# A change to a kernel

A Trainium2 kernel in Tile. Each change is traced through the code before it is run; then its result is given, and at the end why.

## The inputs

From the reference program:

~~~python
D_MODEL = 1024
BATCH = 1
SEQ = 256
DEPTH = 1
N_HEADS = 8
N_KV_HEADS = 2
HEAD_DIM = 64
WINDOW = 128
BLOCK = 128
ATTN_Q = N_HEADS * HEAD_DIM
ATTN_KV = N_KV_HEADS * HEAD_DIM
N_BUCKETS = 32
MAX_EXACT = N_BUCKETS // 2
MAX_DISTANCE = 128
GM_WIDTH = 512
GM_GROUPS = 4
GM_GROUP_DIM = GM_WIDTH // GM_GROUPS
GM_CHUNK = 128
IN_WIDTH = ATTN_Q + 2 * ATTN_KV + 2 * GM_WIDTH + 2 * D_MODEL
N_GROUPS = 4
EXPERTS_PER_GROUP = 8
N_EXPERTS = N_GROUPS * EXPERTS_PER_GROUP
TOP_K = 2
D_EXPERT = 512
MOE_BLOCK = 128
EPS = 1e-6
NEG = -1e30
DEPTH_2 = 2
CHUNK = 64
CONV_CH = 512
CONV_WIDTH = 3
GLA_HEADS = 4
GLA_DK = 64
GLA_DV = 128
GLA_KW = GLA_HEADS * GLA_DK
GLA_VW = GLA_HEADS * GLA_DV
GATE_RANK = 16
GATE_NORMALIZER = 16.0
GATE_LOG_MIN = -1.0
MIX_WIDTH = CONV_CH + GLA_VW
IN_WIDTH_2 = 3 * CONV_CH + 2 * GLA_KW + 2 * GLA_VW + GATE_RANK
D_FF = 2816
N_EXPERTS_2 = 8
D_FF_EXPERT = 2816
N_DENSE = (DEPTH_2 + 1) // 2
N_MOE = DEPTH_2 // 2
LN_EPS = 1e-5
RMS_EPS = 1e-6
def setup_inputs(seed=0):
    out = dict(first_inputs(seed))
    for name, value in second_inputs(seed + 1).items():
        if name != "x":
            out[name + "_2"] = value
    return out
def setup_inputs(seed=0):
    import zlib
    import numpy as np
    out = dict(_drawn_inputs(seed))
    spreads = {}
    factors = {'sinks': 4.456,
     'gm_ln_g': 3.038,
     'gm_ln_b': 2.764,
     'b_router_g': 8.0,
     'b_router_e': 3.885,
     'gk_b_2': 7.548,
     'gla_norm_w_2': 5.591}
    for name, (base, spread) in spreads.items():
        noise = np.random.default_rng([zlib.crc32(name.encode()), seed]).standard_normal(out[name].shape)
        drawn = base * np.exp(spread * noise) if base else spread * noise
        out[name] = jnp.asarray(drawn.astype(out[name].dtype))
    for name, factor in factors.items():
        out[name] = (out[name] * factor).astype(out[name].dtype)
    return out
~~~

## The kernel

This version passes the check below. Parts that the changes do not touch are left out, as marked.

~~~python
from contextlib import ExitStack
import numpy as np
import concourse.bass as bass
import concourse.tile as tile
from concourse import mybir
F32 = mybir.dt.float32
F32R = mybir.dt.float32r
BF16 = mybir.dt.bfloat16
I32 = mybir.dt.int32
U32 = mybir.dt.uint32
PSUM = bass.MemoryType.PSUM
DRAM = bass.MemoryType.DRAM
# ... lines 13 to 15 left out
P = 128
SEQ = 256
D = 1024
KD = D // P
# ... lines 20 to 44 left out
def laid_out(I):
# ... lines 46 to 51 left out
    def rows(a):
        return np.reshape(a, (1, -1))
# ... lines 54 to 63 left out
    put("sink", rows(I["sinks"][0]))
    put("br1", np.concatenate([rows(I["b_router_g"][0]), rows(I["b_router_e"][0])], axis=1))
# ... lines 66 to 82 left out
    gm[:, 0] = rows(I["gm_ln_g"][0])
    gm[:, 1] = rows(I["gm_ln_b"][0])
    gm[:, 2] = I["gm_w_s"][0].transpose(1, 0, 2).reshape(P, 512)
    gm[:, 3] = rows(I["gm_b_s"][0])
# ... lines 87 to 91 left out
class Build:
    def __init__(self, tc, es, ins, out, dbg=None):
        self.tc, self.nc, self.I, self.out, self.dbg = tc, tc.nc, ins, out, dbg
        self.es = es
        self.const = es.enter_context(tc.tile_pool(name="const", bufs=1))
        self.ringp = es.enter_context(tc.tile_pool(name="ring", bufs=1))
        self.ring = self.ringp.tile([P, RING * 4096], F32, name="w")
        self.free = list(range(2 * RING))
        self.extra = []
# ... lines 101 to 107 stand in the diff
        self.order = []
        self.last = {}
# ... lines 110 to 128 stand in the diff
            parts, half = self.tiles[key]
            slots = [[k] if half else [k, k ^ 1] for k in self.free
# ... lines 131 to 137 left out
            for view, src in parts:
                self.nc.sync.dma_start(view(t), src)
# ... lines 140 to 147 stand in the diff
        self.send()
    def ahead(self, i=None, most=RING):
        nc = self.nc
        n = next(k for k, j in enumerate(self.todo) if j >= (self.at if i is None else i))
        while self.nxt < len(self.todo) and self.nxt < n + min(most, AHEAD + 1):
# ... lines 153 to 155 left out
            _, key, part = self.jobs[k]
            if key not in self.live and k != i:
                break
            src = part(self.there(key))
# ... lines 160 to 169 left out
            nc.scalar.activation(shaped(hi), src, AF.Copy)
# ... lines 171 to 174 left out
            if self.last[key] == k:
                self.used(key)
    def run(self):
# ... lines 178 to 186 stand in the diff
            elif key is not None:
                run(self.there(key))
                if self.last[key] == self.at:
                    self.used(key)
                self.catch_up()
# ... lines 192 to 200 stand in the diff
            x[0] -= 1
    def settled(self, need):
        if any(need(i, c) for i, c in self.pending):
            self.catch_up(True)
    def finish(self):
        while self.chain:
            self.chain.pop(0)()
    def ps(self, tag="mm", name=None):
        return self.psum.tile([P, 512], F32, name=name or tag, tag=tag)
    def new_phase(self, name, cut=True):
        if self.phase is not None:
            self.phase.close()
        self.phase = ExitStack()
        if cut:
            pool = self.phase.enter_context(self.tc.tile_pool(name=name + "_w", bufs=1))
            self.cut = pool.tile([P, AHEAD + 1, 2, 1024], F32R, name="wh")
        self.pp = self.phase.enter_context(self.tc.tile_pool(name=name, bufs=1))
    def t(self, shape, name, dt=F32, bufs=None, tag=None):
        kw = {} if bufs is None else {"bufs": bufs}
        return self.pp.tile(shape, dt, name=name, tag=tag or name, **kw)
    def sm(self, shape, name, dt=F32):
        return self.small.tile(shape, dt, name=name, tag=name)
    def dump(self, name, ap):
        if self.dbg is not None:
# ... lines 225 to 229 left out
    def mm(self, out, lhsT, rhs, start, stop):
        self.nc.tensor.matmul(out, lhsT=lhsT, rhs=rhs, start=start, stop=stop)
# ... lines 232 to 236 left out
    def split(self, hi, lo, x):
        nc = self.nc
        nc.scalar.activation(hi, x, AF.Copy)
# ... lines 240 to 270 left out
        self.spare = "acc"
# ... lines 272 to 297 left out
    def transposed(self, hi, lo, A, B, tmp=None):
        nc = self.nc
        todo = []
        for g in range(KD // 2):
# ... lines 302 to 304 left out
            for a in range(2):
                j = jj + a
                src, dst = ps[:, a * 256:(a + 1) * 256], d[:, a, :]
                if g % 2 == 0:
                    nc.vector.tensor_scalar(out=dst, in0=src, scalar1=A[:, j:j + 1], scalar2=B[:, j:j + 1],
                                            op0=OP.mult, op1=OP.add)
                else:
                    nc.scalar.activation(dst, src, AF.Identity, scale=A[:, j:j + 1], bias=B[:, j:j + 1])
            if hi is not None:
                todo.append(lambda jj=jj, d=d: self.split(hi[:, jj:jj + 2, :], lo[:, jj:jj + 2, :], d))
                if len(todo) > 1:
                    todo.pop(0)()
        for f in todo:
            f()
        self.spare = "mm"
# ... lines 320 to 323 left out
    def setup(self):
        nc, I = self.nc, self.I
# ... lines 326 to 338 left out
        self.grow = [self.const.tile([P, D], F32, name=f"grow{i}") for i in range(2)]
        self.cs = self.const.tile([P, 16], F32, name="cs")
        self.gkw = self.const.tile([16, 2, 256], F32, name="gkw")
        self.ones = self.const.tile([P, P], F32, name="ones")
        nc.gpsimd.memset(self.ones, 1.0)
# ... lines 344 to 346 left out
        nc.scalar.activation(self.cs, self.tab("c"), AF.Silu)
        nc.vector.tensor_sub(self.upper, self.tab("tril"), self.ident)
    def ada_bias(self, i):
        ap = self.I["b_ada"][0:1, :] if i == 0 else self.I["ada_b_2"][i - 1:i, :]
        for k in range(2):
# ... lines 352 to 392 stand in the diff
                    self.pending.discard((i, c))
                s = self.sm([P, P], "ada_s")
                if c in (4, 5, 10, 11):
                    nc.vector.scalar_tensor_tensor(out=s, in0=ps[:, 0:P], scalar=1.0 if i > 0 else 0.0,
                                                   in1=self.bias_a[:, i % 2, c // 6 * 2 + c % 2, :],
                                                   op0=OP.add, op1=OP.add)
                    if i > 0:
                        nc.vector.tensor_scalar_mul(s, s, 1.0 / ALPHA)
                    dst = self.grow[0 if c < 10 else 1]
                    for g in range(4):
                        o = (c % 2) * 512 + g * P
# ... lines 404 to 410 stand in the diff
                self.transpose(ps[:, 0:P], s)
                k = slice(c * 4, c * 4 + 4)
# ... lines 413 to 419 stand in the diff
        sh, sc = self.mod[i][:, o:o + 8], self.mod[i][:, o + 8:o + 16]
        self.settled(lambda k, c: k == i and c // 6 == which - 1 and c % 6 < 4)
        A = self.sm([P, 8], "ss_a")
        nc.vector.tensor_mul(A, sc, g)
        if b is None:
# ... lines 425 to 436 left out
    def rel_bias_step(self, k):
# ... lines 438 to 440 left out
        for half in range(2):
            n, lt = self.rel_n[k % 2][:, half], self.rel_l[k % 2][:, half]
            q = self.pos[:, SEQ:].rearrange("p (b i q) -> p b i q", b=2, i=4)[:, blk, 2 * half:2 * half + 2, q0:q0 + nq]
            nc.gpsimd.tensor_tensor(out=n.rearrange("p i (q s) -> p i q s", q=nq),
                                    in0=q.unsqueeze(3).to_broadcast([P, 2, nq, ns]),
                                    in1=self.npk[:, 0:ns].unsqueeze(1).unsqueeze(1).to_broadcast([P, 2, nq, ns]),
                                    op=OP.add)
            nc.scalar.activation(lt, n, AF.Sign, bias=th[:, 0:1])
            nc.vector.scalar_tensor_tensor(out=lt, in0=n, scalar=th[:, 1:2], in1=lt, op0=OP.is_lt, op1=OP.is_equal)
    def rel_bias_rows(self, k):
        blk, nq, ns, q0 = (1, 2, 256, 2 * k) if k < 4 else (0, 4, 128, 4 * (k - 4))
        ps = self.ps()
# ... lines 453 to 455 left out
        self.nc.scalar.activation(dst, ps.rearrange("p (q s) -> p q s", q=nq), AF.Copy)
# ... lines 457 to 472 left out
    def first_block(self):
        nc, I, J = self.nc, self.I, self.job
# ... lines 475 to 484 left out
        def wjob(c, m, evac):
            def split(t):
                return view(t, c)[:, :, m * P:(m + 1) * P]
            def run(wh, wl):
                ps = self.ps()
                self.mm3([(ps[:, 0:SEQ], (wh[:, j, :], wl[:, j, :]), (self.hh[:, j, :], self.hl[:, j, :]),
                           j == 0, j == KD - 1) for j in range(KD)], 1)
                evac(ps[:, 0:SEQ])
            J(run, ("win", c), split)
        def qjob(i):
            def split(t):
                return view(t, 0).rearrange("p j (two h d) -> p j two h d", two=2, d=64)[:, :, :, i, :]
            def run(wh, wl):
                ps = self.ps()
                self.mm3([(ps[:, 0:SEQ], (wh[:, j, :], wl[:, j, :]), (self.hh[:, j, :], self.hl[:, j, :]),
                           j == 0, j == KD - 1) for j in range(KD)], 1)
                nc.scalar.activation(self.qT[:, i, :], ps[:, 0:SEQ], AF.Copy)
            J(run, ("win", 0), split)
        def gvjob(c, n0, dst0):
            box = {}
            for half in range(2):
                def split(t, half=half):
                    return view(t, c)[:, 4 * half:4 * half + 4, n0:n0 + 256]
                def run(wh, wl, half=half):
                    if half == 0:
                        box["ps"] = [self.ps(), self.ps()]
                    self.mm3([(box["ps"][t][:, 0:256], [h[:, half * 4 + jj, t * P:(t + 1) * P] for h in (self.hh, self.hl)],
                               (wh[:, jj, :], wl[:, jj, :]), half == jj == 0, half * 4 + jj == KD - 1)
                              for jj in range(4) for t in range(2)], 0)
                    if half == 1:
                        for t in range(2):
                            nc.scalar.activation(self.gv[:, t, dst0:dst0 + 256], box["ps"][t][:, 0:256],
                                                 AF.Gelu_apprx_tanh)
# ... lines 518 to 522 left out
        def xn(t):
# ... lines 524 to 526 left out
        step, rows = self.rel_bias_step, self.rel_bias_rows
# ... lines 528 to 602 left out
        def softmax(blk):
# ... lines 604 to 614 left out
            def last():
                nc.scalar.activation(e, e, AF.Exp)
                nc.vector.tensor_add(d, d, e)
                nc.vector.reciprocal(d, d)
                nc.gpsimd.tensor_tensor(out=s, in0=s, in1=d.unsqueeze(2).to_broadcast([P, 8, n]), op=OP.mult)
# ... lines 620 to 643 left out
        def gm_w():
# ... lines 645 to 647 left out
            tril = self.tab("tril").unsqueeze(1).to_broadcast([P, 4, P])
# ... lines 649 to 666 left out
        def ya_split():
            ya = self.t([P, 3, 4, SEQ], "yas", F32R, tag="s")
            self.yah, self.yal, self.ybl = ya[:, 0], ya[:, 1], ya[:, 2]
            self.split(self.yah, self.yal, self.ya)
        def yb_split():
            self.ybh = self.t([P, 4, SEQ], "ybh", F32R, tag="xn1")
            self.split(self.ybh, self.ybl, self.gu)
        def steps():
            self.chain += [lambda: gm_ln(0), lambda: gm_ln(1), gm_w, lambda: scores1(0), lambda: scores1(1), turn_v]
            self.chain += [lambda: scores0(0), lambda: scores0(1), lambda: gm_mix(0), lambda: gm_mix(1)]
            self.chain += softmax(1) + softmax(0) + [ya_begin] + attend(1) + attend(0) + [ya_split, yb_split]
# ... lines 678 to 681 left out
        def sig(dst, m):
            return lambda ps: nc.scalar.activation(dst()[:, m, :], ps, AF.Copy)
        def sigmoid(g, a, b):
            nc.scalar.activation(g[:, a:b, :], g[:, a:b, :], AF.Sigmoid)
        sga, sgb = lambda: self.sga, lambda: self.sgb
# ... lines 687 to 693 stand in the diff
        gvjob(3, 0, 256)
        J(steps)
# ... lines 696 to 702 stand in the diff
        for m in range(2):
# ... lines 704 to 710 stand in the diff
        self.ada_jobs(0, [10])
        for m in range(2):
            wjob(7, m, sig(sgb, 6 + m))
        self.ada_jobs(0, [11])
# ... lines 715 to 722 left out
        def merge_job(key, q):
            def split(t):
                return t.rearrange("p (i n) -> p i n", i=4)[:, :, q * 256:(q + 1) * 256]
            def run(wh, wl):
                yh, yl = (self.yah, self.yal) if key == "pa" else (self.ybh, self.ybl)
                ps = self.ps()
                self.mm3([(ps[:, a * 256:(a + 1) * 256], [w[:, i, a * P:(a + 1) * P] for w in (wh, wl)],
                           (yh[:, i, :], yl[:, i, :]), a == i == 0, a == 1 and i == 3)
                          for a in range(2) for i in range(4)], 1)
                sl = slice(2 * q, 2 * q + 2)
                ps = ps.rearrange("p (a b) -> p a b", a=2)
                if key == "pa":
                    nc.vector.tensor_mul(self.sga[:, sl, :], self.sga[:, sl, :], ps)
                else:
                    nc.vector.tensor_mul(self.sgb[:, sl, :], self.sgb[:, sl, :], ps)
                    nc.gpsimd.tensor_add(self.sga[:, sl, :], self.sga[:, sl, :], self.sgb[:, sl, :])
                    self.later.append([1, lambda: self.split(self.mh[:, sl, :], self.ml[:, sl, :], self.sga[:, sl, :])])
            J(run, key, split)
        for q in range(4):
            merge_job("pa", q)
            if q % 2 == 0:
                self.ada_jobs(1, [q // 2])
# ... lines 745 to 749 left out
        for q in range(4):
            merge_job("pb", q)
            if q == 0:
                self.ada_jobs(1, [2])
        def out_jobs(key, w, lhs, kt, order):
            for n, c in enumerate(order):
# ... lines 756 to 758 left out
                for i in range(4):
                    def split(t, i=i):
                        return t.rearrange("p (i n) -> p i n", i=4)[:, i:i + 1, :]
                    def run(wh, wl, kk=c * 4 + i, first=n == i == 0, last=n * 4 + i == kt - 1):
                        if first:
                            self.acc = [self.ps("acc") for _ in range(4)]
                        xh, xl = lhs(kk)
                        self.mm3([(self.acc[t * 2 + h], [x[:, t * P:(t + 1) * P] for x in (xh, xl)],
                                   [w[:, 0, h * 512:(h + 1) * 512] for w in (wh, wl)], first, last)
                                  for t in range(2) for h in range(2)], 0)
# ... lines 769 to 773 left out
    def logits(self, hT, name, n, w):
        nc = self.nc
        c0, g = COL[name].start, P // w
        ps, pt = self.ps(), self.ps()
# ... lines 778 to 780 left out
        sums, L = self.sm([P, 512], "sv"), self.t([P, 2, n], "lg")
# ... lines 782 to 809 left out
        ps = self.ps()
# ... lines 811 to 856 left out
        ps = self.ps()
# ... lines 858 to 875 left out
        ps = self.ps()
# ... lines 877 to 879 left out
    def first_moe(self):
        nc, I, J = self.nc, self.I, self.job
        box = {}
        def rows():
            xn = self.t([P, 2, D], "mxn", tag="mxt", bufs=2)
            box["lp"] = self.t([P, 2, 8], "lp")
            nc.gpsimd.memset(box["lp"], -BIG)
            return [xn[:, t, :] for t in range(2)]
        def route():
            xn, lp = self.xn, box["lp"]
# ... lines 890 to 931 left out
        self.slots = slots
# ... lines 933 to 936 left out
        def gather(b):
            Pm = box["Pm"]
            XT = self.t([P, KD, 4, C1], "mxt", bufs=2)
            for jj in range(0, KD, 2):
# ... lines 941 to 947 left out
                for a in range(2):
                    j = jj + a
                    nc.vector.tensor_scalar(out=XT[:, j].rearrange("p e s -> p (e s)"), in0=ps[:, a * 256:(a + 1) * 256],
                                            scalar1=self.mA[:, j:j + 1], scalar2=self.mB[:, j:j + 1],
                                            op0=OP.mult, op1=OP.add)
            self.batch = getattr(self, "batch", {})
            self.batch[b] = (Pm, XT)
        def combine(e):
            PT, Yh, Yl = self.pend.pop(e)
            for t in range(2):
                for Y in (Yh, Yl):
                    for dh in range(2):
                        r = slice(64 * dh, 64 * dh + 64)
                        self.mm(self.acc[t * 2 + dh], PT[r, t * P:(t + 1) * P], Y[r, :],
                                e == 0 and Y is Yh, e == NE1 - 1 and Y is Yl)
        def many():
            def body(e, rk, w):
                XY = self.t([P, 2, D], "ov_x", tag="mxt", bufs=2)
                X, Y = XY[:, 0, :].rearrange("p (j s) -> p j s", j=KD), XY[:, 1, :]
                for base in (C1, C1 + P):
                    Pt = [self.t([P, P], f"ov_p{t}", tag="mH", bufs=2) for t in range(2)]
                    PT = self.t([P, 256], "ov_pt", tag="mPT", bufs=2)
# ... lines 970 to 972 left out
                    for nm in ("w_gate", "w_up"):
                        ps = self.ps()
                        for j in range(KD):
                            wt = self.t([P, FE1], "ov_wt", tag="mYl", bufs=2)
# ... lines 977 to 979 left out
                        gu.append(ps)
                    s, HT = (self.t([P, 512], f"ov_{x}", tag="mYh", bufs=2) for x in ("s", "ht"))
                    self.ov_hidden(gu[0], gu[1], 512, s, HT)
                    for h in range(2):
                        sl = slice(h * 512, (h + 1) * 512)
                        ps = self.ps()
                        for i in range(4):
                            wt = self.t([P, 512], "ov_wt", tag="mYl", bufs=2)
# ... lines 988 to 991 left out
                    for t in range(2):
                        for h in range(2):
                            sl = slice(h * 512, (h + 1) * 512)
                            ps = self.ps()
                            self.mm(ps, PT[:, t * P:(t + 1) * P], Y[:, sl], True, True)
                            y = self.t([P, 512], "ov_s", tag="mYh", bufs=2)
# ... lines 998 to 1004 stand in the diff
        J(lambda: setattr(self, "pend", {}))
        J(lambda: gather(0))
        J(lambda: self.weights())
        J(many)
        J(lambda: setattr(self, "acc", [self.ps("acc") for _ in range(4)]))
        for e in range(NE1):
# ... lines 1011 to 1019 left out
            def proj(t, e=e, a=0, half=0, box=box):
# ... lines 1021 to 1024 left out
                w3 = t.rearrange("p (j n) -> p j n", j=4)
                for jj in range(4):
                    j = half * 4 + jj
                    for fh in range(2):
                        self.mm(ps[64 * fh:64 * fh + 64, a * 256:(a + 1) * 256], XT[:, j, e % 4, :],
                                w3[:, jj, fh * 256:(fh + 1) * 256], j == 0, j == KD - 1)
                if half == 0:
                    return
                if a == 0:
                    box["s"] = self.t([P, 256], "msg", bufs=2)
                    nc.scalar.activation(box["s"], ps[:, 0:256], AF.Silu)
                else:
                    H = self.t([P, 256], "mH", bufs=2)
                    nc.vector.tensor_mul(H, box["s"], ps[:, 256:512])
                    box["H"] = H
            def middle(e=e, box=box):
# ... lines 1041 to 1048 left out
                PT = self.t([P, 256], "mPT", F32R, bufs=2)
                nc.scalar.activation(PT, ps[:, 0:256], AF.Copy)
# ... lines 1051 to 1058 left out
                HT = self.t([P, 2, 2, C1], "mHT", bufs=2)
                nc.vector.tensor_copy(HT.rearrange("p a b c -> p (a b c)"), ps[:, 0:256])
                box["HT"] = HT
            def down(t, e=e, half=0, box=box):
                w3 = t.rearrange("p (i n) -> p i n", i=2)
# ... lines 1064 to 1066 left out
                for ii in range(2):
                    i = half * 2 + ii
                    for dh in range(2):
                        self.mm(ps[64 * dh:64 * dh + 64, :], box["HT"][:, i % 2, i // 2, :],
                                w3[:, ii, dh * 512:(dh + 1) * 512], i == 0, i == 3)
                if half == 0:
                    return
                Yh = self.t([P, 512], "mYh", F32R, bufs=2)
                Yl = self.t([P, 512], "mYl", F32R, bufs=2)
                nc.scalar.activation(Yh, ps, AF.Copy, scale=box["ws"])
# ... lines 1077 to 1083 left out
            if e % 4 == 2 and e < NE1 - 4:
                J(lambda b=e // 4 + 1: places(b))
                J(lambda b=e // 4 + 1: gather(b))
# ... lines 1087 to 1093 stand in the diff
            self.xn = xn() if xn else [self.t([P, D], f"xn{t}") for t in range(2)]
# ... lines 1095 to 1101 stand in the diff
        A, B = self.scale_shift(l + 1, which, self.tab(g[0]), None if b is None else self.tab(b[0]))
        self.ahead()
        self.transposed(hi, lo, A, B, tmp)
        self.gain(self.xn, g[1], None if b is None else b[1])
    def gain(self, xn, g, b):
# ... lines 1107 to 1109 left out
        if b is not None:
            rb = self.t([P, D], "row_b")
            self.bcast_row(rb, b)
        for t in range(2):
            nc.gpsimd.tensor_mul(self.x[t], xn[t], rg)
            if b is not None:
                nc.gpsimd.tensor_add(self.x[t], self.x[t], rb)
    def mixer(self, l):
        nc, I, J = self.nc, self.I, self.job
        w = I["w_in_2"][l]
        def begin():
# ... lines 1121 to 1126 left out
                g, b = ("final_g", I["final_g"].unsqueeze(0)), None
            else:
# ... lines 1129 to 1135 stand in the diff
        for c in range(6):
            self.weight(("win2", l, c), [(lambda t: t.rearrange("p (j n) -> p j n", j=KD),
                                          w[:, c * 512:(c + 1) * 512].rearrange("(j p) n -> p j n", p=P))])
        def wjob(c, m, n, evac):
            def split(t):
# ... lines 1141 to 1143 left out
            def run(wh, wl):
                ps = self.ps()
                o = ps[0:n, 0:SEQ]
                self.mm3([(o, (wh[:, j, :], wl[:, j, :]), (self.uh[:, j, :], self.ul[:, j, :]), j == 0, j == KD - 1)
                          for j in range(KD)], 1)
                evac(o)
            J(run, ("win2", l, c), split)
        def vjobs():
            box = {}
            for q in range(4):
                def split(t, q=q):
                    return t.rearrange("p (j n) -> p j n", j=KD)[:, 2 * q:2 * q + 2, :]
                def run(wh, wl, q=q):
                    if q == 0:
                        box["ps"] = [self.ps(), self.ps()]
                    self.mm3([(box["ps"][t], [u[:, 2 * q + jj, t * P:(t + 1) * P] for u in (self.uh, self.ul)],
                               (wh[:, jj, :], wl[:, jj, :]), q == jj == 0, 2 * q + jj == KD - 1)
                              for jj in range(2) for t in range(2)], 0)
                    if q == 3:
                        self.v2 = self.t([P, 2, 512], "v2", tag="xn0")
                        for t in range(2):
                            nc.scalar.activation(self.v2[:, t, :], box["ps"][t], AF.Copy)
                J(run, ("win2", l, 4), split)
        def glow(o):
            self.gl = self.t([16, SEQ], "gl")
            nc.vector.tensor_copy(self.gl, o)
            self.chain += gate()
# ... lines 1171 to 1190 left out
        def decayed():
# ... lines 1192 to 1203 left out
            def last():
                nc.scalar.activation(self.t1, self.t1, AF.Exp)
                nc.gpsimd.tensor_mul(self.t1, self.t1, self.k2)
                self.dec = self.t([P, 8], "dec")
                nc.scalar.activation(self.dec.unsqueeze(2), bl, AF.Exp)
# ... lines 1209 to 1212 left out
                ps = box["ps"] = [self.ps(), self.ps()]
# ... lines 1214 to 1281 left out
        def gated():
# ... lines 1283 to 1287 left out
            def split():
                yh, yl = self.t([P, 4, SEQ], "ygh", F32R, tag="xn0"), self.t([P, 4, SEQ], "ygl", F32R, tag="row_b")
                self.split(yh, yl, self.y[:, 4:8, :])
                self.yc = [self.t([P, 4, SEQ], "ych", F32R, tag="o"), self.t([P, 4, SEQ], "ycl", F32R, tag="xn1")]
                self.yg = [yh, yl]
            return [lambda: y(0), lambda: y(1), split]
        def conv(m):
            def f(o):
# ... lines 1296 to 1299 left out
                for k in (1, 2):
                    c = (2 - k) * 4 + m
                    nc.vector.scalar_tensor_tensor(out=y[:, k:], in0=z[:, :SEQ - k], scalar=w[:, c:c + 1], in1=y[:, k:],
                                                   op0=OP.mult, op1=OP.add)
            return f
        def conv_out(m):
            def f(o):
                nc.vector.tensor_mul(self.y[:, m, :], self.y[:, m, :], o)
                self.chain.append(lambda: self.split(self.yc[0][:, m, :], self.yc[1][:, m, :], self.y[:, m, :]))
            return f
        def ev(name, m, f=AF.Copy):
# ... lines 1311 to 1320 left out
        def steps(f):
            def g():
                self.chain += f()
# ... lines 1324 to 1326 left out
        for m in range(2):
            wjob(3, m, P, ev("q2", m))
# ... lines 1329 to 1344 stand in the diff
        steps(gated)
        for m in range(4):
# ... lines 1347 to 1349 left out
    def ffn(self):
        nc, I, J = self.nc, self.I, self.job
        wg, wu, wd = I["ffn_w_gate_2"][0], I["ffn_w_up_2"][0], I["ffn_w_down_2"][0]
        def begin():
            self.uh = self.t([P, KD, SEQ], "uh", F32R)
            self.ul = self.t([P, KD, SEQ], "ul", F32R)
# ... lines 1356 to 1362 stand in the diff
            n = min(512, FF2 - c * 512)
            nm = n // P
# ... lines 1365 to 1370 left out
            for m in range(nm):
                for a, key in enumerate(("fg", "fu")):
                    def split(t, n=n, m=m):
                        return t[:, :KD * n].rearrange("p (j n) -> p j n", j=KD)[:, :, m * P:(m + 1) * P]
                    def run(wh, wl, m=m, a=a, box=box, nm=nm):
                        if a == 0:
                            if m == 0:
                                box["Hl"] = self.t([P, 4, SEQ], "fHl", F32R, bufs=2)
                                box["Hh"] = self.t([P, 4, SEQ], "fHh", F32R, bufs=2)
                        ps = self.ps()
                        self.mm3([(ps[:, 0:256], (wh[:, j, :], wl[:, j, :]), (self.uh[:, j, :], self.ul[:, j, :]),
                                   j == 0, j == KD - 1) for j in range(KD)], 1)
                        if a == 0:
                            box["s"] = self.t([P, SEQ], "fs", bufs=2)
                            nc.scalar.activation(box["s"], ps[:, 0:256], AF.Silu)
                        else:
                            H = self.t([P, SEQ], "fH", bufs=2)
# ... lines 1388 to 1394 stand in the diff
                def run(wh, wl, m=m, c=c, box=box):
                    k = c * 4 + m
                    if k == 0:
                        self.acc = [self.ps("acc") for _ in range(4)]
                    H, Hh = box["Hl"], box["Hh"]
                    self.mm3([(self.acc[t * 2 + h], [x[:, m, t * P:(t + 1) * P] for x in (Hh, H)],
                               [w[:, 0, h * 512:(h + 1) * 512] for w in (wh, wl)], k == 0, k == NF - 1)
                              for t in range(2) for h in range(2)], 0)
                J(run, ("fd", c), split)
    def second_moe(self):
        nc, I, J = self.nc, self.I, self.job
        wg, wu, wd = I["moe_w_gate_2"][0], I["moe_w_up_2"][0], I["moe_w_down_2"][0]
        NC = 6
        def rows():
            xn = self.t([P, 2, D], "nxn", tag="nxtl")
            return [xn[:, t, :] for t in range(2)]
        def begin():
# ... lines 1412 to 1415 left out
            nc.scalar.activation(self.nxh[0], self.xn[0], AF.Copy)
            self.transposed(None, hT, self.mA, self.mB)
            nc.vector.tensor_sub(self.nxl[0], self.xn[0], self.nxh[0].bitcast(F32))
            nc.scalar.activation(self.nxh[1], self.xn[1], AF.Copy)
            nc.gpsimd.tensor_sub(self.nxl[1], self.xn[1], self.nxh[1].bitcast(F32))
            L = self.logits(hT, "wr2", NE2, 32)
            v, f = self.top2(L, "t2")
            self.dispatch(v, f, NE2)
            for t in range(2):
                nc.scalar.activation(self.x[t], self.xn[t], AF.Copy)
# ... lines 1426 to 1428 left out
        def places(b):
            Pm = [self.t([P, 2, C2], f"np{t}", F32R, bufs=2) for t in range(2)]
# ... lines 1431 to 1474 left out
        def proj_jobs(e, c, box):
            n = min(512, FF2 - c * 512)
            nj = 1024 // n
            for a, key in enumerate(("g2", "u2")):
                for q in range(KD // nj):
                    def split(t, n=n, q=q, nj=nj):
                        q = q % (1024 // n)
                        return t.rearrange("p (j n) -> p j n", n=n)[:, q * nj:(q + 1) * nj, :]
                    def run(wh, wl, a=a, q=q, nj=nj, n=n):
                        _, Xh, Xl = self.batch[e // 2]
                        s0 = slice((e % 2) * C2, (e % 2) * C2 + C2)
                        if q == 0:
                            box[a] = self.ps()
                        self.mm3([(box[a][:, 0:n], [x[:, q * nj + jj, s0] for x in (Xh, Xl)],
                                   (wh[:, jj, :], wl[:, jj, :]), q == jj == 0, q * nj + jj == KD - 1)
                                  for jj in range(nj)], 0)
                        if q == KD // nj - 1:
                            if a == 0:
                                box["s"] = self.t([P, 512], "ns")
                                nc.scalar.activation(box["s"][:, 0:n], box[0][:, 0:n], AF.Silu)
                            else:
                                box["H"] = self.t([P, 512], "nH", bufs=2)
                                nc.vector.tensor_mul(box["H"][:, 0:n], box["s"][:, 0:n], box[1][:, 0:n])
                    J(run, (key, e, c, q * n // 1024), split)
        def turn(e, c, box):
            n = min(512, FF2 - c * 512)
            def run():
                ps = self.ps()
                for i in range(n // P):
                    self.transpose(ps[:, i * P:(i + 1) * P], box["H"][:, i * P:(i + 1) * P])
                hi = self.t([P, 512], "nTh", F32R)
                lo = self.t([P, 512], "nTl", F32R)
                nc.scalar.activation(hi[:, 0:n], ps[:, 0:n], AF.Copy)
                nc.vector.tensor_sub(lo[:, 0:n], ps[:, 0:n], hi[:, 0:n].bitcast(F32))
                box["T"] = (hi, lo)
            J(run)
        def down_jobs(e, c, box, eb):
            n = min(512, FF2 - c * 512)
            nm = n // P
            for m in range(nm):
                def split(t, m=m):
                    return t.rearrange("p (i n) -> p i n", i=2)[:, m % 2:m % 2 + 1, :]
                def run(wh, wl, m=m):
                    k = c * 4 + m
                    if k == 0:
                        eb["Y"] = [self.ps("acc"), self.ps("acc")]
                    hi, lo = box["T"]
                    self.mm3([(eb["Y"][h], [x[:, m * P:(m + 1) * P] for x in (hi, lo)],
                               [w[:, 0, h * 512:(h + 1) * 512] for w in (wh, wl)], k == 0, k == FF2 // P - 1)
                              for h in range(2)], 0)
                J(run, ("d2", e, c, m // 2), split)
        def weights_of_slots(e, eb):
            def run():
                Pm = self.batch[e // 2][0]
                ps = self.ps()
                for t in range(2):
                    self.mm(ps[:, 256:256 + NE2], Pm[t][:, e % 2, :].bitcast(F32), self.W[:, t, :], t == 0, t == 1)
                for t in range(2):
                    self.transpose(ps[:, t * P:(t + 1) * P], Pm[t][:, e % 2, :].bitcast(F32))
                PT = self.t([P, 256], "nPT", F32R, bufs=2)
                nc.scalar.activation(PT, ps[:, 0:256], AF.Copy)
                ws = self.sm([P, 1], "mws")
                nc.vector.tensor_copy(ws, ps[:, 256 + e:257 + e])
                eb["PT"], eb["ws"] = PT, ws
# ... lines 1539 to 1550 left out
        def combine(e, eb):
            def run():
                Yh, Yl = eb["Yh"]
                for t in range(2):
                    for h in range(2):
                        sl = slice(h * 512, (h + 1) * 512)
                        ps = self.ps()
                        self.mm(ps, eb["PT"][:, t * P:(t + 1) * P], Yh[:, sl], True, False)
                        self.mm(ps, eb["PT"][:, t * P:(t + 1) * P], Yl[:, sl], False, True)
                        dst = self.x[t][:, sl]
                        nc.vector.tensor_add(dst, dst, ps)
            J(run)
        def many():
            def body(e, rk, w):
                Pt = self.t([P, 2, P], "ov_p", tag="nPT", bufs=2)
                X = self.t([P, KD, P], "ov_x", tag="row_g")
                PT = self.t([P, 256], "ov_pt", tag="nPT", bufs=2)
                ws = self.t([P, 1], "ov_ws")
                self.ov_gather(rk, w, C2, [Pt[:, t, :] for t in range(2)], self.nxh, self.nxl, X, PT, ws)
                acc = [self.ps("acc"), self.ps("acc")]
                s = self.t([P, 512], "ov_s", tag="nH", bufs=2)
# ... lines 1572 to 1575 left out
                for c in range(NC):
# ... lines 1577 to 1584 left out
                    for h in range(2):
                        for i in range(n // P):
                            k = c * 4 + i
                            product(acc[h], HT[:, i * P:(i + 1) * P],
# ... lines 1589 to 1591 left out
                for h in range(2):
                    sl = slice(h * 512, (h + 1) * 512)
                    nc.vector.scalar_tensor_tensor(out=Y[:, sl], in0=acc[h], scalar=ws, in1=self.grow[1][:, sl],
                                                   op0=OP.mult, op1=OP.mult)
                for t in range(2):
                    for h in range(2):
                        sl = slice(h * 512, (h + 1) * 512)
                        ps = self.ps()
# ... lines 1600 to 1606 stand in the diff
        J(first)
        prev = None
        waiting = None
        for e in range(NE2):
            eb = {}
            for c in range(NC):
                n = min(512, FF2 - c * 512)
                for half in range(n // 256):
                    rows = slice(half * 512, half * 512 + (512 if n == 512 else D))
                    for key, w in (("g2", wg), ("u2", wu)):
                        self.weight((key, e, c, half), [(lambda t, n=n: t.rearrange("p (j n) -> p j n", n=n),
                                                         w[e][rows, c * 512:c * 512 + n].rearrange("(j p) n -> p j n", p=P))],
# ... lines 1619 to 1622 left out
            for c in range(NC):
                box = {}
                proj_jobs(e, c, box)
                if e == c == 0:
                    J(lambda: self.settled(lambda _, c: c > 9))
# ... lines 1628 to 1631 left out
                if prev is not None:
# ... lines 1633 to 1639 left out
                if c == 1 and waiting is not None:
                    combine(*waiting)
                    waiting = None
                if more and c == NC - 3:
                    J(lambda b=e // 2 + 1: self.chain.extend([lambda: places(b), lambda: None] + gather(b)))
                prev = (e, c, box, eb)
        down_jobs(*prev)
        def end(eb=prev[3]):
# ... lines 1648 to 1651 left out
            y = [self.sm([P, 512], "sv") for _ in range(2)]
# ... lines 1653 to 1718 left out
~~~

## The check

Each version is built for the chip and then run in the instruction-level simulator with its race detector on. The run must end, and the outputs must be finite and agree with the reference within bounds. A version can fail by a data race, a semaphore race, a deadlock, NaN or inf, wrong values, a read of memory that it has not written, or a refusal by the build. The simulator fills memory that was never written with NaN and refuses most reads of bytes that still belong to an earlier tile. Tile gives a tile its slot at its first write; tiles of one tag take their slots in the order in which the code first writes them, while other ready work may be reordered; a deadlock over slots is found when the kernel is built.

## Change 1, to the kernel above

~~~diff
--- before.py
+++ after.py
@@ -101,7 +101,6 @@
         self.psum = es.enter_context(tc.tile_pool(name="psum", bufs=4, space=PSUM))
         self.dram = es.enter_context(tc.tile_pool(name="scratch", bufs=1, space=DRAM))
         self.small = es.enter_context(tc.tile_pool(name="small", bufs=2))
-        self.accp = es.enter_context(tc.tile_pool(name="accp", bufs=1))
         self.phase = None
         self.jobs = []
         self.tiles = {}
@@ -110,19 +109,18 @@
         self.live = {}
         self.sent = 0
         self.later = []
-        self.slow = []
         self.chain = []
         self.spare = "mm"
         self.walls = []
         self.pending = set()
     def weight(self, key, parts, half=False):
         self.tiles[key] = parts, half
-    def job(self, run, key=None, split=None, slow=False):
+    def job(self, run, key=None, split=None):
         if key is not None:
             if key not in self.last:
                 self.order.append(key)
             self.last[key] = len(self.jobs)
-        self.jobs.append((run, key, "slow" if slow else split))
+        self.jobs.append((run, key, split))
     def send(self):
         while self.sent < len(self.order):
             key = self.order[self.sent]
@@ -140,8 +138,6 @@
             self.live[key] = t, slots[0]
             self.sent += 1
     def there(self, key):
-        while key not in self.live:
-            self.slow.pop(0)()
         return self.live[key][0]
     def used(self, key):
         self.free += self.live.pop(key)[1]
@@ -178,9 +174,7 @@
         self.todo = [i for i, j in enumerate(self.jobs) if callable(j[2])]
         self.parts, self.nxt = {}, 0
         for self.at, (run, key, split) in enumerate(self.jobs):
-            if split == "slow":
-                run(self.there(key), lambda key=key: self.used(key))
-            elif split is not None:
+            if split is not None:
                 self.ahead(self.at)
                 run(*self.parts.pop(self.at))
                 self.catch_up()
@@ -192,9 +186,8 @@
             else:
                 run()
     def catch_up(self, all=False):
-        for tasks, n in ((self.chain, 0 if all else 2), (self.slow, len(self.slow) if all else 3)):
-            for _ in range(min(n, len(tasks))):
-                tasks.pop(0)()
+        for _ in range(0 if all else min(2, len(self.chain))):
+            self.chain.pop(0)()
         while all and self.later or self.later and self.later[0][0] <= 0:
             self.later.pop(0)[1]()
         for x in self.later:
@@ -352,41 +345,24 @@
             o = (4 + 6 * k) * 512
             self.nc.gpsimd.dma_start(self.bias_a[0:P:32, i % 2, 2 * k:2 * k + 2, :],
                                      ap[:, o:o + 1024].rearrange("o (c g n) -> (o g) c n", g=4, n=P))
-    def ada_jobs(self, i, chunks, vector=False):
+    def ada_jobs(self, i, chunks):
         nc = self.nc
         w = self.I["w_ada"][0] if i == 0 else self.I["ada_w_2"][i - 1]
         for c in chunks:
             key = ("ada", i, c)
             self.weight(key, [(lambda t: t.rearrange("p (j n) -> p j n", j=KD),
                                w[:, c * 512:(c + 1) * 512].rearrange("(j p) n -> p j n", p=P))])
-            def run(t, done=None, c=c):
+            def run(t, c=c):
                 self.pending.add((i, c))
                 if c == 0 and i > 0:
                     self.ada_bias(i)
                 w3 = t.rearrange("p (j n) -> p j n", j=KD)
                 o = 0 if i == 0 else 8
-                if vector:
-                    def mul(j):
-                        nc.scalar.activation(w3[:, j, :], w3[:, j, :], AF.Copy, scale=self.cs[:, o + j:o + j + 1])
-                    def add(n):
-                        nc.gpsimd.tensor_add(w3[:, 0:n, :], w3[:, 0:n, :], w3[:, n:2 * n, :])
-                    def last():
-                        acc = self.accp.tile([P, 512], F32, name="ada_acc", tag="ada_acc")
-                        nc.gpsimd.tensor_add(acc, w3[:, 0, :], w3[:, 1, :])
-                        done()
-                        self.later.append([4, lambda: sums(c, acc)])
-                    self.slow += [lambda j=j: mul(j) for j in range(KD)] + [lambda: add(4), lambda: add(2), last]
-                else:
-                    ps = self.ps(self.spare)
-                    for j in range(KD):
-                        for g in range(4):
-                            self.mm(ps[32 * g:32 * g + 32, 0:P], self.cs[:, o + j:o + j + 1].to_broadcast([P, 32]), w3[:, j, g * P:(g + 1) * P],
-                                    j == 0, j == KD - 1)
-                    rows(c, ps)
-            def sums(c, acc):
                 ps = self.ps(self.spare)
-                for g in range(4):
-                    self.mm(ps[32 * g:32 * g + 32, 0:P], self.ones[:, 0:32], acc[:, g * P:(g + 1) * P], True, True)
+                for j in range(KD):
+                    for g in range(4):
+                        self.mm(ps[32 * g:32 * g + 32, 0:P], self.cs[:, o + j:o + j + 1].to_broadcast([P, 32]), w3[:, j, g * P:(g + 1) * P],
+                                j == 0, j == KD - 1)
                 rows(c, ps)
             def rows(c, ps):
                 if c in (4, 5, 10, 11):
@@ -404,7 +380,7 @@
                         nc.gpsimd.partition_broadcast(dst[:, o:o + P], s[32 * g:32 * g + 1, :])
                 else:
                     nc.vector.tensor_copy(s, ps[:, 0:P])
-                    self.later.append([1 if self.spare == "mm" else 4, lambda: cols(c, s)])
+                    self.later.append([1, lambda: cols(c, s)])
             def cols(c, s):
                 self.pending.discard((i, c))
                 ps = self.ps(self.spare)
@@ -413,7 +389,7 @@
                 nc.vector.scalar_tensor_tensor(out=self.mod[i][:, k], in0=ps[:, 0:P:32],
                                                scalar=1.0 if c in (2, 3, 8, 9) else 0.0,
                                                in1=self.tab(f"ada_b{i}")[:, k], op0=OP.add, op1=OP.add)
-            self.job(run, key, slow=vector)
+            self.job(run, key)
     def scale_shift(self, i, which, g, b=None):
         nc = self.nc
         o = 0 if which == 1 else 24
@@ -687,7 +663,7 @@
         wjob(1, 2, gelu_evac(0))
         wjob(1, 3, gelu_evac(1))
         wjob(2, 0, gelu_evac(2))
-        self.ada_jobs(0, [4], True)
+        self.ada_jobs(0, [4])
         wjob(2, 1, gelu_evac(3))
         gvjob(2, 256, 0)
         J(self.rel_bias_load)
@@ -696,7 +672,7 @@
         self.ada_jobs(0, [5])
         wjob(3, 2, sig(sga, 0))
         wjob(3, 3, sig(sga, 1))
-        self.ada_jobs(0, [6], True)
+        self.ada_jobs(0, [6])
         for m in range(4):
             wjob(4, m, sig(sga, 2 + m))
         self.ada_jobs(0, [7])
@@ -704,7 +680,7 @@
             wjob(5, m, sig(sga, 6 + m))
         for m in range(2):
             wjob(5, 2 + m, sig(sgb, m))
-        self.ada_jobs(0, [8], True)
+        self.ada_jobs(0, [8])
         for m in range(4):
             wjob(6, m, sig(sgb, 2 + m))
         self.ada_jobs(0, [9])
@@ -998,7 +974,7 @@
                             nc.vector.tensor_mul(y, ps, self.grow[1][:, sl])
                             nc.vector.tensor_add(self.x[t][:, sl], self.x[t][:, sl], y)
             self.overflow(NE1, C1, body)
-        self.enter("moe1", 0, True, rows, 1, [3, 4])
+        self.enter("moe1", 0, True, rows, [(1, [3, 4])])
         J(route)
         J(lambda: places(0))
         J(lambda: self.counts())
@@ -1087,7 +1063,7 @@
             for half in range(2):
                 J(lambda t, f=down, half=half: f(t, half=half), ("d", e, half))
         J(lambda: combine(NE1 - 1))
-    def enter(self, name, grow, rms, xn, i, chunks):
+    def enter(self, name, grow, rms, xn, chunks):
         def begin():
             self.settled(lambda _, c: c // 2 == (2 + 3 * grow))
             self.new_phase(name, name != "moe1")
@@ -1095,7 +1071,8 @@
             self.add_normed(self.acc, self.grow[grow], self.xn, RMS_EPS if rms else LN_EPS / ALPHA ** 2, rms)
         self.walls.append(len(self.jobs))
         self.job(begin)
-        self.ada_jobs(i, chunks)
+        for i, c in chunks:
+            self.ada_jobs(i, c)
         for t in range(2):
             self.job(lambda t=t: self.turn(t))
     def modulated(self, l, which, g, b, hi, lo, tmp=None):
@@ -1129,7 +1106,7 @@
                 g, b = ("ln2_g0", I["ln2_g_2"][0:1, :]), ("ln2_b0", I["ln2_b_2"][0:1, :])
             tmp = self.t([P, KD, SEQ], "u_tmp", tag="y")
             self.modulated(l, 1, g, b, self.uh, self.ul, lambda g: tmp[:, 2 * g:2 * g + 2, :])
-        self.enter(f"mix{l}", 1, l == 0, None, l + 1, [6, 7])
+        self.enter(f"mix{l}", 1, l == 0, None, ([(1, [6, 7, 8])], [(2, [4, 5, 6, 7])])[l])
         J(begin)
         self.weight(("win2", l, 6), [(lambda t: t[:, 0:KD * 16].rearrange("p (j n) -> p j n", j=KD),
                                       w[:, 3072:3088].rearrange("(j p) n -> p j n", p=P))])
@@ -1329,16 +1306,14 @@
         for m in range(2):
             wjob(3, 2 + m, P, ev("k2", m))
         steps(decayed)
-        self.ada_jobs(l + 1, ([5], [8])[l], True)
+        self.ada_jobs(l + 1, ([5], [8])[l])
         vjobs()
         steps(recurrence)
-        self.ada_jobs(l + 1, ([8], [9])[l], True)
+        self.ada_jobs(l + 1, [9])
         for m in range(4):
             wjob(1, m, P, ev("z", m))
         for m in range(4):
             wjob(2, m, P, conv(m))
-        if l == 0:
-            self.ada_jobs(1, [9], True)
         J(alloc_sg)
         for m in range(4):
             wjob(5, m, P, ev("sg", m, AF.Silu))
@@ -1356,7 +1331,7 @@
             tmp = [self.t([P, 4, SEQ], "u_tmp", tag="fHl", bufs=2) for _ in range(2)]
             self.modulated(0, 2, ("ln1_g0", I["ln1_g_2"][0:1, :]), ("ln1_b0", I["ln1_b_2"][0:1, :]),
                            self.uh, self.ul, lambda g: tmp[g // 2][:, g % 2 * 2:g % 2 * 2 + 2, :])
-        self.enter("ffn", 0, False, None, 1, [10, 11])
+        self.enter("ffn", 0, False, None, [(1, [10, 11]), (2, [0, 1])])
         J(begin)
         NF = FF2 // P
         for c in range(6):
@@ -1388,7 +1363,7 @@
                             nc.vector.tensor_mul(H, box["s"], ps[:, 0:256])
                             self.split(box["Hh"][:, m, :], box["Hl"][:, m, :], H)
                     J(run, (key, c), split)
-            self.ada_jobs(2, ([0, 1], [2], [3], [4], [5], [])[c], True)
+            self.ada_jobs(2, ([2], [3], [], [], [], [])[c])
             for m in range(nm):
                 def split(t, m=m, nm=nm):
                     return t[:, :nm * D].rearrange("p (i n) -> p i n", i=nm)[:, m:m + 1, :]
@@ -1600,7 +1575,7 @@
                         self.mm(ps, PT[:, t * P:(t + 1) * P], Y[:, sl], True, True)
                         nc.vector.tensor_add(self.x[t][:, sl], self.x[t][:, sl], ps)
             self.overflow(NE2, C2, body)
-        self.enter("moe2", 0, False, rows, 2, [10, 11])
+        self.enter("moe2", 0, False, rows, [(2, [10, 11])])
         J(begin)
         J(lambda: places(0))
         J(lambda: self.counts())
~~~

### Trace

1. The hunks, in order.
- Pool `accp` (`ada_acc`, [P,512] F32) and list `self.slow` go; `job` loses `slow`.
- `there` no longer drains `slow`; the `"slow"` branch of `run` goes; `catch_up` pops `chain` only.
- `ada_jobs` loses the ScalarE/GpSimd path: every chunk takes `self.ps(self.spare)` and 32 matmuls.
- The `cols` delay becomes 1 also when `spare` is `"acc"` (was 4).
- First block: chunks (0,4), (0,6), (0,8) move to TensorE, same places.
- `enter` takes a list of (layer, chunks).
- mix0 entry: (1,[6,7,8]); mix1 entry: (2,[4,5,6,7]); in the mixers (1,5), (1,9), (2,8), (2,9).
- ffn entry adds (2,[0,1]); the ffn loop now has (2,2) at c=0 and (2,3) at c=1.
- moe1 and moe2 entries: same chunks, new form.

2. Is every chunk still computed once? Layer 0: 4 to 11 printed, unchanged in place. Layer 1: 0, 1, 2 at the merges, 3, 4 at moe1, 6, 7, 8 at the mix0 entry, 5 and 9 in mixer 0, 10, 11 at ffn. Layer 2: 0, 1 at the ffn entry, 2, 3 in the ffn loop, 4 to 7 at the mix1 entry, 8, 9 in mixer 1, 10, 11 at moe2. All twelve appear for layers 1 and 2.

3. Is `self.grow[0]` overwritten early? Chunks 4, 5 write `dst = self.grow[0 if c < 10 else 1]`. Its readers are `add_normed(self.acc, self.grow[grow], ...)` at entries with grow 0: moe1, ffn, moe2. (1,4) follows moe1's `begin`; (1,5) sits in mixer 0, before the ffn entry reads; (2,4), (2,5) are written at the mix1 entry, after the ffn entry and before moe2. The mix1 entry reads `grow[1]`, written by (1,10), (1,11), next written by (2,10), (2,11) after moe2's `begin`. Each value is read between its write and the next one. Whether `gain` reads `grow` is left out.

4. `bias_a` slot `i % 2`: `ada_bias(2)` fires on `c == 0 and i > 0`, now at the ffn entry after (1,10), (1,11). It writes slot 0, last read by (0,11) in the first block; (1,10), (1,11) read slot 1. Slot 0 is next read by (2,4), one phase later. `mod[2]` is a separate entry from `mod[1]`, which ffn's `modulated(0, 2, ...)` reads.

5. Are `mod` columns written before `scale_shift` reads them? `settled(lambda k, c: k == i and c // 6 == which - 1 and c % 6 < 4)` flushes `later` when a needed chunk is pending, and `pending.add((i, c))` stands at the top of `run`. mix1 needs (2,0..3), issued in ffn; ffn needs (1,6..9), moe2 needs (2,6..9), all issued in earlier phases. The flush line covers any `cols` still queued.

6. The matmul group. For j=0, g=0..3: output `ps[32g:32g+32, 0:128]`, start true; j=7 stop. Four groups share one bank on four quadrants. The Trainium skill, page "PSUM — Partial Sum Buffer", states that a first matmul clears bits only on the quadrants it writes, so g=1 does not clear g=0. Operands are F32 SBUF over 128 partitions, one row tile, 128 columns of a 512-column bank. Result: sum over j and p of `cs[p, o+j] * w3[p, j, n]`, the sum the removed `mul`, `add`, `sums` formed. `cs` is written in `setup`.

7. Can `there(key)` now miss? Only the slow path held a ring slot across jobs, through `done()`. Now `if self.last[key] == self.at: self.used(key)` frees it in the same job and `used` ends in `self.send()`. Slots come back earlier than before. Entry ada weights follow `self.walls.append`; the wall handling is left out.

8. PSUM slots at entries. `spare` is set `"acc"` near line 271 and reset by `self.spare = "mm"` at the end of `transposed`; lines 240 to 297, `add_normed` and `turn` among them, are left out. Tag `"acc"` has `bufs=4`. With delay 1, the first `catch_up` decrements the entry to 0 and the next one runs `cols`. mix1 entry: ps(2,4), ps(2,5), ps(2,6), ps(2,7), then `cols(6)` in the catch-up of job (2,7). `cols(7)` stands at 0 and waits, since the `turn` jobs take `else: run()` with no catch-up. Each of these tiles is read by the next VectorE line (`scalar_tensor_tensor` or `tensor_copy`), so it is released without waiting for later work. The four old `self.acc` tiles are handed to `add_normed` in `begin`, earlier in program order. No cycle forms among printed lines.

9. Does a deferred `cols` land on `"acc"` while four accumulators are live? mix1: `begin` runs `scale_shift` for chunks 0..3, none pending, then `transposed` resets `spare`. `cols(7)` runs in the first `wjob` catch-up on `"mm"`. ffn entry: 10, 11, (2,0), (2,1), `cols(2,0)` in the last ada job, `cols(2,1)` after `begin`, on `"mm"`. mix0: `cols(6)` after job 7, `cols(7)` after job 8, `cols(8)` on `"mm"`.

10. ffn loop, tag `"mm"`. c=0: (2,2) runs before `k == 0` takes four `"acc"` tiles; `cols(2,2)` follows in a down job's catch-up. c=1: (2,3) runs with all four live, but `spare` is `"mm"`, and each gate/up tile is drained inside its own job. One or two `"mm"` tiles are live out of four.

11. `ada_s`, `small` pool, `bufs=2`: can three be live? A copy of `s` lives until its `cols`. mix0: s6 written; s7 written, `cols(6)` in the same catch-up; s8 written while s7 waits: two live. s8 takes s6's slot, whose reader `self.transpose(ps[:, 0:P], s)` is already issued. ffn: s10, s11 are read at once by `partition_broadcast`; s(2,0) and s(2,1) are the two live. mix1: s4, s5 broadcast at once, s6, s7 live; `cols(7)` runs in the first `wjob`, long before (2,8). In mixer 0, s8 is freed before (1,5). First block: `wjob`s separate the chunks. The count never exceeds two.

12. Mixer `"mm"` pressure from chains. The ada job adds one tile, then `vjobs` holds two over four jobs while `cols(2,8)` takes one in q=0's catch-up; the work holding `box["ps"] = [self.ps(), self.ps()]` is queued by `steps(recurrence)`, after `vjobs()`, so that pair does not add to these. Ada jobs still call `catch_up`, popping two chain steps, where the slow branch popped none, so the chain runs ahead by two steps. When the chain pair is released is in lines 1209 to 1281, left out.

13. Weighing. Chunk coverage, `grow`, `bias_a` and `mod` orders close on printed lines; SBUF use shrinks; no semaphore is hand-written. The riskiest new access is the third `ada_s` write at the mix0 entry, closed by `self.later.append([1, lambda: cols(c, s)])`, which issues `cols(6)` before s8 is written. The residual risk is a PSUM slot deadlock in left-out chain code. The printed lines point to a pass.

Verdict before the run: it passes the check (chance of passing: 77 in 100).

### Result

The version passed the check.

## Why change 1 passed

A near version deadlocked:

~~~text
DeadlockException: Deadlock detected!
Tile ada_s_5946 (needed by I-5947, InstTensorCopy from kernel.py::382) is waiting for a slot of tag 'ada_s' (without tag= or offset=, a tile's tag is its name) of pool 'small' (bufs=2); all of that tag's slots are held by ada_s_5874, ada_s_5910.
If the tiles on a line above must be live at the same time, raise bufs= for their tag or give some of them another tag.
  line 1688, in kernel: with tile.TileContext(nc) as tc, tc.manual_schedule(), ExitStack() as es:
~~~

From that version to this one:

~~~diff
--- before.py
+++ after.py
@@ -381,5 +381,5 @@
                 else:
                     nc.vector.tensor_copy(s, ps[:, 0:P])
-                    self.later.append([1 if self.spare == "mm" else 4, lambda: cols(c, s)])
+                    self.later.append([1, lambda: cols(c, s)])
             def cols(c, s):
                 self.pending.discard((i, c))
~~~

The tightest place is the tag `ada_s`: pool `small` has `bufs=2`, and a column chunk's `s` holds its slot until `cols` issues `self.transpose(ps[:, 0:P], s)`. The change gives the mix0 entry three column chunks in a row, `(1, [6, 7, 8])`.

`self.later.append([1, lambda: cols(c, s)])` keeps this right. The `catch_up` of job 6 lowers the count to 0, that of job 7 runs `cols` for chunk 6, and job 8's `tensor_copy` takes the slot whose reader is already issued.

The near version keeps `1 if self.spare == "mm" else 4`. With 4, the count of chunk 6 stands at 3 after job 6 and at 2 after job 7, so job 8 writes a third `s` before either reader is issued. The message matches: `ada_s_5946`, needed by an `InstTensorCopy`, waits on slots held by `ada_s_5874` and `ada_s_5910`. These are likely chunks 8, 6 and 7; the message does not name them. That `spare` is `"acc"` there follows from the two results differing, since `self.spare = "acc"` is printed but the function around it is left out. The original kernel had the same 4, but each entry took two chunks only.

The rule comes from the message: tiles of one tag that must be live together cannot outnumber `bufs`. That deadlock arose in the build, so no program resulted. A chip run of this version: not run.

The trace in hindsight. Step 11 decided it, and step 13 named the closing line.

Step 7, "Only the slow path held a ring slot across jobs", is false: `("win", 4)` holds its slot over four `wjob`s. The slow path alone held one past its last job.

Step 11, "`wjob`s separate the chunks", is false for (0,9) and (0,10), which are adjacent; the live count there is still two.

Steps 3 (`gain`), 7 (walls), 8 and 9 (`spare`, `add_normed`, `turn`) and 12 (chain pair) rested on left-out lines. The pass settles the `"mm"` slot doubt of step 12: the build found no deadlock. The near version supports `spare` being `"acc"` at the entry.

To carry over. When a change puts more producers of one tag back to back and their readers are deferred by a countdown, step the countdown job by job and check that the oldest tile's reader is issued before the write that would exceed `bufs`.
